# Two-layer trunk: modulated FFNs, latent attention, spatial gate and convolution

A Trainium2 kernel in Tile, and a series of changes to it. Each change is traced through the code, then its result is given.

The kernel keeps the residual stream in `h` and runs a list of jobs for two layers, each with FFN and mixing blocks. Weights are loaded into `raw` tiles and, the ada weights aside, split into high and low parts, and `mm3` or `mm3x` sums three PE products per block into a PSUM bank. `ps` gives the tag `mm` six banks and the tag `sm` two; ACT and DVE evacuate them, and `resid` adds the result to `h`. Norms between blocks run as generators from `chain`, interleaved with matmuls: column sums on PE, a root on ACT, a broadcast matmul, then `split_norm` into `xh` and `xl`. Tile derives the semaphores, while pools and slots decide when a buffer can be reused.

## The inputs

The reference program's inputs, by name, type and shape:

~~~text
x: float32 [1, 256, 1024]
c: float32 [1, 1024]
ctx: float32 [1, 256, 1024]
c_ctx: float32 [1024]
w_ada: float32 [2, 1024, 9216]
b_ada: float32 [2, 9216]
g_ffn1: float32 [2, 1024]
w_ffn1_in: float32 [2, 1024, 5632]
w_ffn1_out: float32 [2, 2816, 1024]
g_mix: float32 [2, 1024]
w_mix_in: float32 [2, 1024, 1952]
g_q_lat: float32 [2, 384]
w_q_up: float32 [2, 384, 768]
g_kv_lat: float32 [2, 256]
w_kv_up: float32 [2, 256, 1024]
g_q_head: float32 [2, 96]
g_k_head: float32 [2, 96]
g_sgu: float32 [2, 4, 64]
w_spatial: float32 [2, 4, 128, 128]
b_spatial: float32 [2, 4, 128]
w_conv: float32 [2, 3, 256]
g_out: float32 [2, 1024]
w_mix_out: float32 [2, 1024, 1024]
g_ffn2: float32 [2, 1024]
w_ffn2_in: float32 [2, 1024, 5632]
w_ffn2_out: float32 [2, 2816, 1024]
~~~

## The kernel

This version passes the check below. Parts that the changes do not touch are left out, as marked.

~~~python
from contextlib import ExitStack
import concourse.bass as bass
import concourse.tile as tile
from concourse import mybir
from concourse._compat import with_exitstack
from concourse.masks import make_identity
F32 = mybir.dt.float32
F32R = mybir.dt.float32r
AF = mybir.ActivationFunctionType
ALU = mybir.AluOpType
AX = mybir.AxisListType
PSUM = bass.MemoryType.PSUM
L = 2
D = 1024
DK = 8
NLAT = 256
NTOK = 512
DFF = 2816
NPAIR = 22
EPS = 1e-6
H = 8
NOPE = 64
ROPE = 32
QK = 96
VD = 64
QL = 384
KVL = 256
QSCALE = QK ** -0.5
LAT = slice(0, 256)
CTX = slice(256, 512)
RAWB = 6
RAWN = 1024
SUBB = 5
SUBN = 1024
VECS = [("b_ada", 72), ("g_ffn1", 8), ("g_mix", 8), ("g_ffn2", 8), ("g_q_lat", 3), ("g_kv_lat", 2),
        ("g_out", 8), ("w_conv", 6), ("gqn", 1), ("gkn", 1), ("b_sp", 4)]
VOFF = {}
# ... lines 38 to 41 left out
NVEC = _o
ROWS = [("gq_pe", 32), ("gq_pp", 32), ("gk_pe", 32), ("gk_pp", 32), ("g_sgu", 256)]
ROFF = {}
# ... lines 45 to 48 left out
NROW = _o
SPARE = "spare"
class Weights:
# ... lines 52 to 78 left out
    def pump(self, preps=None):
        nc = self.nc
        go = True
        left = preps if preps is not None else (0 if self.hold else 1 << 30)
        while go:
            go = False
            while self.dma_i < len(self.raws) and self.dma_i < self.raw_pref + RAWB:
                raw = self.raws[self.dma_i]
                t = self.pool.tile([128, RAWN], F32, tag="raw", name="raw", bufs=RAWB)
                nc.sync.dma_start(out=t[:, 0:raw["n"]], in_=raw["ap"])
                self.raw_t[self.dma_i] = t
                self.dma_i += 1
                go = True
            while left > 0 and self.prep_i < len(self.subs) and self.prep_i < self.sub_pref + SUBB:
                if self.subs[self.prep_i] is None:
                    self.sub_t[self.prep_i] = self._parts(F32)
                    self.prep_i += 1
                    left -= 1
                    continue
                r, (off, n, gains) = self.subs[self.prep_i]
                if r >= self.dma_i:
                    break
                left -= 1
                eng = nc.gpsimd if self.low == "g" or (self.low == "a" and self.prep_i % 2) else nc.vector
                t = self.raw_t[r]
                hi, lo = self._parts()
                step = n // len(gains)
                for i, g in enumerate(gains):
                    a, b = i * step, (i + 1) * step
                    src = t[:, off + a:off + b]
                    if g is None:
                        nc.scalar.activation(hi[:, a:b], src, AF.Copy)
                        eng.tensor_tensor(lo[:, a:b], src, hi[:, a:b].bitcast(F32), ALU.subtract)
                    else:
                        nc.scalar.activation(hi[:, a:b], src, AF.Copy, scale=g())
                        nc.vector.scalar_tensor_tensor(
                            lo[:, a:b], src, g(), hi[:, a:b].bitcast(F32), ALU.mult, ALU.subtract)
                self.sub_t[self.prep_i] = (hi, lo)
                self.prep_i += 1
                self.raw_left[r] -= 1
                if self.raw_left[r] == 0:
                    self._raw_done(r)
                go = True
    def _parts(self, dt=F32R):
        return [self.pool.tile([128, SUBN], dt, tag=t, name=t, bufs=SUBB) for t in ("whi", "wlo")]
    def _raw_done(self, r):
        self.raw_fin[r] = True
        while self.raw_pref < len(self.raws) and self.raw_fin[self.raw_pref]:
            self.raw_pref += 1
    def take(self):
        self.pump()
        i = self.use_i
        self.use_i += 1
        if i not in self.sub_t:
            self.pump(i + 1 - self.prep_i)
        assert i in self.sub_t, f"weight {i} of {len(self.subs)} is not prepared"
        hi, lo = self.sub_t.pop(i)
        return i, hi, lo
    def done(self, i):
        self.sub_fin[i] = True
        while self.sub_pref < len(self.subs) and self.sub_fin[self.sub_pref]:
            self.sub_pref += 1
        self.pump()
    def take_raw(self):
        self.pump()
        r = self.adas[self.ada_i]
        self.ada_i += 1
        assert r in self.raw_t, f"raw {r} is not loaded"
        return r, self.raw_t[r]
    def done_raw(self, r):
        self._raw_done(r)
        self.pump()
@with_exitstack
def hybrid_trunk_kernel(ctx: ExitStack, tc: tile.TileContext, io: dict, out: bass.AP):
    nc = tc.nc
    PE, ACT, DVE, SP = nc.tensor, nc.scalar, nc.vector, nc.sync
    cp = ctx.enter_context(tc.tile_pool(name="const", bufs=1))
    wp = ctx.enter_context(tc.tile_pool(name="w", bufs=1))
    hp = ctx.enter_context(tc.tile_pool(name="h", bufs=1))
    xp = ctx.enter_context(tc.tile_pool(name="x", bufs=1))
    tp = ctx.enter_context(tc.tile_pool(name="t", bufs=1))
    ps = ctx.enter_context(tc.tile_pool(name="ps", bufs=1, space=PSUM))
    ident = cp.tile([128, 128], F32, name="ident")
    ones = cp.tile([128, 128], F32, name="ones")
    epsc = cp.tile([128, 1], F32, name="epsc")
    scr = cp.tile([128, 1], F32, name="scr")
    cs = cp.tile([128, DK, 32], F32, name="cs")
    craw = cp.tile([128, DK, 2], F32, name="craw")
    vec = cp.tile([128, L, NVEC], F32, name="vec")
    trig = cp.tile([128, 2, 2, 32], F32, name="trig")
    mods = cp.tile([128, L, 9, DK, 2], F32, name="mods")
    amod = cp.tile([128, L, 3, DK, 2], F32, name="amod")
    qtab = cp.tile([128, 2, 2, 32], F32, name="qtab")
    ktab = cp.tile([128, 2, 2, 32], F32, name="ktab")
    gqk = cp.tile([128, 1], F32, name="gqk")
    h = hp.tile([128, DK, NTOK], F32, name="h")
    def vcol(l, name, j=0, n=1):
        o, _ = VOFF[name]
        return vec[:, l, o + j:o + j + n]
    def rowv(l, name):
        o, n = ROFF[name]
        return st["row"][:, o:o + n]
    def mm_bank():
        return ps.tile([128, 512], F32, tag="mm", name="mm", bufs=6)
    def tr_bank():
        return mm_bank()
    def sm_bank():
        return ps.tile([128, 512], F32, tag="sm", name="sm", bufs=2)
    def temp(n, tag, bufs=2, dt=F32):
        return tp.tile([128, n], dt, tag=tag, name=tag, bufs=bufs)
    def new_scratch():
        t = tp.tile([128, 4, 256], F32, tag="scratch", name="scratch", bufs=1)
        st["scr"], st["scr_u"], st["scr_d"] = t, 0, 0
        return t
    def scr_u():
        st["scr_u"] ^= 1
        return st["scr"][:, st["scr_u"]]
    def scr_d():
        st["scr_d"] ^= 1
        return st["scr"][:, 2 + st["scr_d"]]
    def preload(func):
        ACT.activation(scr, ones[:, 0:1], func)
    st = {}
    def wspec(ap, n, subs, gains=None):
        off, out_ = 0, []
        for i, m in enumerate(subs):
            out_.append({"ap": ap[:, off:off + m], "n": m, "subs": [(0, m, [None] if gains is None else gains[i])]})
            off += m
        assert off == n
        return out_
    jobs = []
    def job(fn, specs=(), ada=False, lead=2):
        flat = []
        for x in specs:
            flat += x if isinstance(x, list) else [x]
        jobs.append((fn, flat, ada, lead))
    pend = []
    def ada_tile(l, c, t):
        half, part = divmod(t, 4)
        def fn(W):
            r, raw = W.take_raw()
            if part == 0:
                st["ada"] = new_scratch()
            acc = st["ada"][:, :, :].rearrange("p (s q) n -> p s (q n)", s=2)
            for kk in range(2):
                k = 2 * part + kk
                src = raw[:, 512 * kk:512 * kk + 512]
                for s in range(2):
                    cv = cs[:, k, s:s + 1]
                    if k == 0:
                        DVE.tensor_scalar(acc[:, s], src, cv, None, ALU.mult)
                    else:
                        DVE.scalar_tensor_tensor(acc[:, s], src, cv, acc[:, s], ALU.mult, ALU.add)
            W.done_raw(r)
            if part == 3:
                a = st["ada"]
                pend.append([2, lambda: ada_sum(l, c, half, a)])
        return fn
    def ada_sum(l, c, half, acc):
        bank = sm_bank()
        for g in range(4):
            PE.matmul(bank[32 * g:32 * g + 32, 0:256], lhsT=ones[:, 0:32], rhs=acc[:, g], start=True, stop=True,
                      skip_group_check=True)
        sb = temp(512, "sa", 2)
        ACT.activation(sb[:, 0:256], bank[:, 0:256], AF.Copy)
        pend.append([1, lambda: ada_finish(l, c, half, sb)])
    def ada_finish(l, c, half, sb):
        trb = sm_bank()
        for e in range(2):
            PE.transpose(trb[:, 128 * e:128 * e + 128], sb[:, 128 * e:128 * e + 128], ident)
        v = trb[:, 0:256].rearrange("p (e s q m) -> p s q e m", e=2, s=2, q=2)[:, :, :, :, 0]
        ks = slice(4 * half, 4 * half + 4)
        m = mods[:, l, c, ks]
        o, _ = VOFF["b_ada"]
        bias = vec[:, l, o + 8 * c + 4 * half:o + 8 * c + 4 * half + 4].rearrange("p (q e) -> p q e", q=2)
        bias = bias.unsqueeze(1).broadcast_to([128, 2, 2, 2])
        DVE.tensor_tensor(m.rearrange("p (q e) s -> p s q e", q=2), v, bias, ALU.add)
        if c in (1, 4, 7):
            i = c // 3
            g = vcol(l, ("g_ffn1", "g_mix", "g_ffn2")[i], 4 * half, 4).unsqueeze(2).broadcast_to([128, 4, 2])
            DVE.scalar_tensor_tensor(amod[:, l, i, ks], m, 1.0, g, ALU.add, ALU.mult)
        if c in (2, 8):
            DVE.tensor_scalar(m, m, 0.5, None, ALU.mult)
    def ada_spec(l, c, t):
        return {"ap": io["w_ada"][9 * l + c - 2, :, 1024 * t:1024 * t + 1024], "n": 1024, "subs": []}
    ada_queue = []
    def ada_job(lead=4):
        if ada_queue:
            l, c, t = ada_queue.pop(0)
            job(ada_tile(l, c, t), [ada_spec(l, c, t)], ada=True, lead=lead)
    def stats(acc, sl, n):
        fin = stats_a(acc, sl, n)
        return fin()
    def stats_a(acc, sl, n):
        bank = sm_bank()
        nt = (sl.stop - sl.start) // 128
        for i in range(nt):
            PE.matmul(bank[:, i:i + 1], lhsT=acc[:, sl.start + 128 * i:sl.start + 128 * i + 128],
                      rhs=ones[:, 0:1], start=True, stop=True)
        m = temp(2, "st_m", 4)
        r = temp(2, "st_r", 4)
        DVE.tensor_scalar(m, bank[:, 0:nt], 1.0 / n, EPS, ALU.mult, ALU.add)
        ACT.activation(m, m, AF.Sqrt)
        def fin():
            DVE.reciprocal(r, m)
            dg = scr_d()
            for i in range(nt):
                DVE.tensor_scalar(dg[:, 128 * i:128 * i + 128], ident, r[:, i:i + 1], None, ALU.mult)
            return dg
        return fin
    def bcast(dg):
        bank = sm_bank()
        PE.matmul(bank[:, 0:256], lhsT=ones, rhs=dg, start=True, stop=True)
        return bank
    def split_norm(src, dst_h, dst_l, rb, a, b=None, eng=None):
        eng = eng or DVE
        u = scr_u()
        DVE.scalar_tensor_tensor(u, src, a, rb, ALU.mult, ALU.mult)
        if b is None:
            ACT.activation(dst_h, u, AF.Copy)
            return lambda: eng.tensor_tensor(dst_l, u, dst_h.bitcast(F32), ALU.subtract)
        ACT.activation(dst_h, u, AF.Identity, bias=b)
        return lambda: eng.scalar_tensor_tensor(dst_l, u, b, dst_h.bitcast(F32), ALU.add, ALU.subtract)
    st["xh"] = xp.tile([128, DK, NTOK], F32R, name="xh")
    st["xl"] = xp.tile([128, DK, NTOK], F32R, name="xl")
    def mod_chunk(l, i, k, half, rb):
        s = 0 if half is LAT else 1
        return split_norm(h[:, k, half], st["xh"][:, k, half], st["xl"][:, k, half], rb,
                          amod[:, l, i, k, s:s + 1], mods[:, l, 3 * i, k, s:s + 1])
    def staggered(makers):
        last = None
        for m in makers:
            nxt = m()
            if last:
                last()
            last = nxt
            yield
        last()
        yield
    def mm3(bank, wh, wl, xh, xl, first, last):
        PE.matmul(bank, lhsT=wh, rhs=xh, start=first, stop=False)
        PE.matmul(bank, lhsT=wh, rhs=xl, start=False, stop=False)
        PE.matmul(bank, lhsT=wl, rhs=xh, start=False, stop=last)
    def mm3x(bank, xh, xl, wh, wl, first, last):
        PE.matmul(bank, lhsT=xh, rhs=wh, start=first, stop=False)
        PE.matmul(bank, lhsT=xh, rhs=wl, start=False, stop=False)
        PE.matmul(bank, lhsT=xl, rhs=wh, start=False, stop=last)
    def resid(l, gc, j, bank, half, first, last_use=False):
        s = 0 if half is LAT else 1
        w = slice(0, 256)
        src = bank[:, half] if bank.shape[1] == 512 and not isinstance(bank, tuple) else bank
        DVE.scalar_tensor_tensor(h[:, j, half], src, mods[:, l, gc, j, s:s + 1], h[:, j, half], ALU.mult, ALU.add)
        if last_use:
            return
        acc = st["acc"]
        if first:
            ACT.activation(acc[:, half], h[:, j, half], AF.Square)
        else:
            sq = temp(256, "sq", 2)
            ACT.activation(sq, h[:, j, half], AF.Square)
            DVE.tensor_tensor(acc[:, half], acc[:, half], sq, ALU.add)
    def new_acc():
        st["acc"] = tp.tile([128, NTOK], F32, tag="acc", name="acc", bufs=1)
    def chain(l, i, half):
        fin = stats_a(st["acc"], half, D)
        yield
        dg = fin()
        yield
        rb = bcast(dg)[:, 0:256]
        yield
        yield from staggered([lambda k=k: mod_chunk(l, i, k, half, rb) for k in range(DK)])
    def step(gen, n=1):
        for _ in range(n):
            if next(gen, "end") == "end":
                return
    def finish(gen):
        for _ in gen:
            pass
    def ffn(l, which, ntok, tail, first=None):
# ... lines 358 to 360 left out
        def in_spec(m):
            return wspec(wi[l, m], 2048, [1024, 1024])
        def half_mm(bank, sub, sl):
            _, wh, wl = sub
            for k in range(DK):
                mm3(bank[:, sl], wh[:, 128 * k:128 * k + 128], wl[:, 128 * k:128 * k + 128],
                    st["xh"][:, k, sl], st["xl"][:, k, sl], k == 0, k == DK - 1)
        def evac(m, ba, bb):
            n = ntok
            sa = temp(512, "sa", 2)
            ACT.activation(sa[:, 0:n], ba[:, 0:n], AF.Silu)
            DVE.tensor_tensor(sa[:, 0:n], sa[:, 0:n], bb[:, 0:n], ALU.mult)
            ACT.activation(st["gh"][:, m, 0:n], sa[:, 0:n], AF.Copy)
            DVE.tensor_tensor(st["gl"][:, m, 0:n], sa[:, 0:n], st["gh"][:, m, 0:n].bitcast(F32), ALU.subtract)
        def start(W):
            st["gpool"] = ExitStack()
            gp = st["gpool"].enter_context(tc.tile_pool(name=f"g{l}{which}", bufs=1))
            st["gh"] = gp.tile([128, NPAIR, ntok], F32R, name="gh")
            st["gl"] = gp.tile([128, NPAIR, ntok], F32R, name="gl")
        job(start)
        def first_two(W):
            c, cc = st.pop("lat_chain"), st.pop("ctx_chain")
            a0, b0, a1 = W.take(), W.take(), W.take()
            banks = [mm_bank() for _ in range(4)]
            def kmm(ks, sl):
                for k in ks:
                    for bank, (_, wh, wl) in zip(banks, (a0, b0, a1)):
                        mm3(bank[:, sl], wh[:, 128 * k:128 * k + 128], wl[:, 128 * k:128 * k + 128],
                            st["xh"][:, k, sl], st["xl"][:, k, sl], k == 0, k == DK - 1)
            step(c, 2)
            kmm((0, 1), LAT)
            step(cc)
            step(c)
            step(cc)
            step(c)
            kmm((2, 3), LAT)
            step(cc)
            preload(AF.Silu)
            finish(c)
            kmm((4, 5, 6, 7), LAT)
            W.pump(1)
            step(cc, 2)
            b1 = W.take()
            half_mm(banks[3], b1, LAT)
            finish(cc)
            W.hold = False
            half_mm(banks[0], a0, CTX)
            W.done(a0[0])
            half_mm(banks[1], b0, CTX)
            evac(0, banks[0], banks[1])
            W.done(b0[0])
            half_mm(banks[2], a1, CTX)
            W.done(a1[0])
            half_mm(banks[3], b1, CTX)
            evac(1, banks[2], banks[3])
            W.done(b1[0])
            W.low = "v"
        def first_one(W):
            c = st.pop("lat_chain")
            a0, b0 = W.take(), W.take()
            ba, bb = mm_bank(), mm_bank()
            preload(AF.Silu)
            sl = slice(0, ntok)
            step(c)
            for k in range(DK):
                step(c)
                for bank, (_, wh, wl) in ((ba, a0), (bb, b0)):
                    mm3(bank[:, sl], wh[:, 128 * k:128 * k + 128], wl[:, 128 * k:128 * k + 128],
                        st["xh"][:, k, sl], st["xl"][:, k, sl], k == 0, k == DK - 1)
            finish(c)
            W.hold = False
            evac(0, ba, bb)
            W.done(a0[0])
            W.done(b0[0])
            W.low = "a"
        def pair_a(W):
            st["ba"] = mm_bank()
            a = W.take()
            half_mm(st["ba"], a, slice(0, ntok))
            W.done(a[0])
        def pair_b(m):
            def fn(W):
                ba, bb = st["ba"], mm_bank()
                b = W.take()
                half_mm(bb, b, slice(0, ntok))
                W.done(b[0])
                evac(m, ba, bb)
            return fn
# ... lines 449 to 462 left out
        def out_spec(j):
            return wspec(wo[l, j], 2816, [1024, 1024, 768])
        def out_mm(bank, sub, k0, nk, sl, dst=None):
            _, wh, wl = sub
            dst = sl if dst is None else dst
            for kk in range(nk):
                k = k0 + kk
                mm3(bank[:, dst], wh[:, 128 * kk:128 * kk + 128], wl[:, 128 * kk:128 * kk + 128],
                    st["gh"][:, k, sl], st["gl"][:, k, sl], k == 0, k == NPAIR - 1)
# ... lines 472 to 491 left out
        def out_last(W):
# ... lines 493 to 498 left out
            for s, (k0, nk) in zip(subs, parts):
                out_mm(bl, s, k0, nk, LAT)
            resid(l, gc, j, bl, LAT, False)
            def work(i):
                out_mm(bc, subs[i], *parts[i], CTX)
                W.done(subs[i][0])
            tail(W, work, lambda: resid(l, gc, j, bc, CTX, False))
        for j in range(DK - 1 if both else DK):
            for i in range(3):
# ... lines 508 to 512 left out
        def end(W):
            st.pop("gpool").close()
        job(end)
    def boundary(l, i):
        def tail(W, work, res_ctx):
            new_scratch()
            c = chain(l, i, LAT)
            work(0)
            step(c)
            W.pump(1)
            step(c)
            work(1)
            step(c)
            W.pump(1)
            step(c, 2)
            work(2)
            res_ctx()
            W.pump(1)
            st["lat_chain"] = c
            st["ctx_chain"] = chain(l, i, CTX)
        return tail
    def mixing(l):
        full = l == 0
        nq = 4 if full else 2
        NQ = nq * 128
        P = {}
        def open_pools(W):
            P["es"] = ExitStack()
            P["per"] = P["es"].enter_context(tc.tile_pool(name=f"per{l}", bufs=1))
            P["es1"] = ExitStack()
            P["p1"] = P["es1"].enter_context(tc.tile_pool(name=f"pa{l}", bufs=1))
            per, p1 = P["per"], P["p1"]
            P["q_tok"] = per.tile([128, nq, H, QK], F32, name="q_tok")
            P["k_tok"] = per.tile([128, 4, H, QK], F32, name="k_tok")
            P["v"] = per.tile([128, 4, 512], F32, name="v")
            P["rqs"] = per.tile([128, nq, H], F32, name="rqs")
            st["row"] = per.tile([128, NROW], F32, name="row")
            SP.dma_start(out=st["row"], in_=io["row"][:, l])
            P["kvh"] = per.tile([128, 2, NTOK], F32R, name="kvh")
            P["kvl"] = per.tile([128, 2, NTOK], F32R, name="kvl")
            P["qlh"] = p1.tile([128, 3, NQ], F32R, name="qlh")
            P["qll"] = p1.tile([128, 3, NQ], F32R, name="qll")
            P["ltn"] = P["k_tok"][:, :, :, :].rearrange("p t h d -> p (t h d)")
            P["nltn"] = 0
            P["kpe"] = p1.tile([128, 4, ROPE], F32, name="kpe")
            P["guv"] = P["q_tok"][:, :, :, :].rearrange("p t h d -> p (t h d)")[:, 0:512 * nq] \
                .rearrange("p (t n) -> p t n", t=nq)
            P["vnh"] = p1.tile([128, nq, 256], F32R, name="vnh")
            P["vnl"] = p1.tile([128, nq, 256], F32R, name="vnl")
            P["stok"] = P["guv"][:, :, 0:256]
            P["cvo"] = p1.tile([128, 2, NQ], F32, name="cvo")
        job(open_pools)
        def mt(n, tag, bufs=2):
            return P["p1"].tile([128, n], F32, tag=tag, name=tag, bufs=bufs)
        def tok_part(banks, subs, k0, n, tiles, W=None):
            for (i, wh, wl), nk in subs:
                for kk in range(nk):
                    k = k0 + kk
                    c = slice(n * kk, n * kk + n)
                    for bk, t in zip(banks, tiles):
                        ts_ = slice(128 * t, 128 * t + 128)
                        mm3x(bk[:, 0:n], st["xh"][:, k, ts_], st["xl"][:, k, ts_], wh[:, c], wl[:, c],
                             k == 0, k == DK - 1)
                k0 += nk
                if W is not None:
                    W.done(i)
        def tok_mm(subs, n, tiles, release, W):
            banks = [mm_bank() for _ in tiles]
            tok_part(banks, subs, 0, n, tiles, W if release else None)
            return banks
        def rstd_of(ssq, n, w, tag):
            m = temp(w, tag + "m", 2)
            r = temp(w, tag + "r", 2)
            DVE.tensor_scalar(m, ssq, 1.0 / n, EPS, ALU.mult, ALU.add)
            ACT.activation(m, m, AF.Sqrt)
            DVE.reciprocal(r, m)
            return r
        def lat_evac(banks, n, name, kpe_tiles=None):
            ssq = temp(2, "ssq", 2)
            for i, bk in enumerate(banks):
# ... lines 593 to 604 left out
        def lat_tr(names, nk, dh, dl, gain):
            src = sum([P.pop(n) for n in names], [])
            n = 128 * len(src)
            for k in range(nk):
                bk = tr_bank()
                for t, o in enumerate(src):
                    PE.transpose(bk[:, 128 * t:128 * t + 128], o[:, 128 * k:128 * k + 128], ident)
                g = vcol(l, gain, k)
                ACT.activation(dh[:, k], bk[:, 0:n], AF.Copy, scale=g)
                DVE.scalar_tensor_tensor(dl[:, k], bk[:, 0:n], g, dh[:, k].bitcast(F32), ALU.mult, ALU.subtract)
        def kv_tr():
            lat_tr(("kvn0", "kvn1"), 2, P["kvh"], P["kvl"], "g_kv_lat")
        def q_tr():
            lat_tr(("qn0", "qn1")[0:nq // 2], 3, P["qlh"], P["qll"], "g_q_lat")
        kv_spec = [wspec(io["w_kv"][l][:, 0:1728], 1728, [864, 864]), wspec(io["w_kv"][l][:, 1728:2304], 576, [576])]
        q_spec = [wspec(io["w_q"][l][:, 0:1536], 1536, [768, 768]), wspec(io["w_q"][l][:, 1536:3072], 1536, [768, 768])]
        def kv_lat(W):
            c, cc = st.pop("lat_chain"), st.pop("ctx_chain")
            P["kvs"] = list(zip([W.take(), W.take(), W.take()], (3, 3, 2)))
            step(c, 3)
            b = [mm_bank(), mm_bank()]
            tok_part(b, P["kvs"][0:1], 0, 288, (0, 1))
            step(cc)
            step(c)
            step(cc)
            step(c, 1)
            tok_part(b, P["kvs"][1:2], 3, 288, (0, 1))
            step(cc)
            finish(c)
            tok_part(b, P["kvs"][2:3], 6, 288, (0, 1))
            W.pump(2)
            step(cc, 3)
            qs = P["qs"] = [(W.take(), 2) for _ in range(2)]
            qb = P["qb"] = [mm_bank(), mm_bank()]
            tok_part(qb, qs, 0, 384, (0, 1))
            finish(cc)
            W.hold = False
            lat_evac(b, 256, "kvn0", (0, 1))
        job(kv_lat, kv_spec + q_spec[0:1])
        def kv_ctx(W):
            b = tok_mm(P["kvs"], 288, (2, 3), True, W)
            lat_evac(b, 256, "kvn1", (2, 3))
            q2 = [(W.take(), 2) for _ in range(2)]
# ... lines 648 to 655 left out
        if full:
            def q_ctx(W):
                b = tok_mm(P["qs"], 384, (2, 3), True, W)
                lat_evac(b, 384, "qn1")
                kv_tr()
                preload(AF.Gelu_apprx_tanh)
            job(q_ctx)
        def k_prep(W):
            kpe = P["kpe"]
            for tab, a, b in ((qtab, "gq_pe", "gq_pp"), (ktab, "gk_pe", "gk_pp")):
                ga = rowv(l, a).unsqueeze(1).broadcast_to([128, 2, ROPE])
                gb = rowv(l, b).unsqueeze(1).broadcast_to([128, 2, ROPE])
                DVE.tensor_tensor(tab[:, 0], trig[:, 0], ga, ALU.mult)
                DVE.tensor_tensor(tab[:, 1], trig[:, 1], gb, ALU.mult)
            DVE.tensor_tensor(gqk, vcol(l, "gqn"), vcol(l, "gkn"), ALU.mult)
            P["pss"] = per_t = P["per"].tile([128, 4], F32, name="pss")
            for t in range(4):
                jk = mt(ROPE, "kj", 2)
                ACT.activation(jk, kpe[:, t], AF.Square, accum_out=per_t[:, t:t + 1])
            kr = P["kr"] = P["p1"].tile([128, 4, ROPE], F32, name="kr")
            t2 = mt(64, "kt2", 1)
            v2 = t2[:, :].rearrange("p (t a b c) -> p t a b c", t=2, a=2, b=2)
# ... lines 678 to 681 left out
            DVE.tensor_tensor(kr[:, 0:2], kpe[:, 0:2], ktab[:, 0], ALU.mult)
            DVE.tensor_tensor(kr[:, 0:2], kr[:, 0:2], t2[:, :].rearrange("p (t e) -> p t e", t=2), ALU.add)
            DVE.tensor_tensor(kr[:, 2:4], kpe[:, 2:4],
                              rowv(l, "gk_pe").unsqueeze(1).broadcast_to([128, 2, ROPE]), ALU.mult)
        job(k_prep)
        uv_spec = [wspec(io["w_uv"][l][:, 2048 * i:2048 * i + 2048], 2048, [1024, 1024]) for i in range(2)]
        def uv_evac(banks, tiles):
            for bk, t in zip(banks, tiles):
                ACT.activation(P["guv"][:, t], bk, AF.Gelu_apprx_tanh)
        def v_norm(tiles):
            for t in tiles:
                v = P["guv"][:, t, 256:512]
# ... lines 694 to 705 left out
        def uv_lat(W):
            P["uvs"] = [(W.take(), 2) for _ in range(4)]
            b = tok_mm(P["uvs"], 512, (0, 1), not full, W)
            uv_evac(b, (0, 1))
            if not full:
                kv_tr()
                q_tr()
                preload(AF.Sqrt)
                v_norm((0, 1))
        job(uv_lat, uv_spec)
        if full:
            def uv_ctx(W):
                b = tok_mm(P["uvs"], 512, (2, 3), True, W)
                uv_evac(b, (2, 3))
                q_tr()
                preload(AF.Sqrt)
                v_norm((0, 1, 2, 3))
            job(uv_ctx)
        def conv_block(i):
            blk, kind = divmod(i, 3)
            def fn(W):
# ... lines 727 to 737 left out
                elif kind == 1:
                    z = P["z"] = P["p1"].tile([128, 2, 258], F32, tag="z", name="z", bufs=1)
# ... lines 740 to 786 left out
        def y_sg(W):
            yh, yl = st["xh"], st["xl"]
            for c in range(2):
                bk = tr_bank()
                for t in range(nq):
                    PE.transpose(bk[:, 128 * t:128 * t + 128], P["stok"][:, t, 128 * c:128 * c + 128], ident)
                g = vcol(l, "g_out", 4 + c)
                ACT.activation(yh[:, 4 + c, 0:NQ], bk[:, 0:NQ], AF.Copy, scale=g)
                DVE.scalar_tensor_tensor(yl[:, 4 + c, 0:NQ], bk[:, 0:NQ], g, yh[:, 4 + c, 0:NQ].bitcast(F32),
                                         ALU.mult, ALU.subtract)
        def halves():
            return (LAT, CTX) if full else (LAT,)
        def y_cv_stats(W):
            new_scratch()
            P["cdg"] = [stats(P["cacc"], s, 256) for s in halves()]
        def y_cv(W):
            yh, yl = st["xh"], st["xl"]
            for s, dg in zip(halves(), P["cdg"]):
                rb = bcast(dg)
                finish(staggered([lambda c=c: split_norm(P["cvo"][:, c, s], yh[:, 6 + c, s], yl[:, 6 + c, s],
                                                         rb[:, 0:256], vcol(l, "g_out", 6 + c), eng=nc.gpsimd if c else None)
                                  for c in range(2)]))
# ... lines 809 to 811 left out
        def k_up(W):
# ... lines 813 to 815 left out
            for t in range(4):
# ... lines 817 to 827 left out
                ACT.activation(m, m, AF.Sqrt, bias=epsc)
                def fin(t=t, bk=bk, m=m, r=r):
                    DVE.reciprocal(r, m)
                    kt = P["k_tok"][:, t]
                    rb = r[:, :].unsqueeze(2)
                    DVE.tensor_tensor(kt[:, :, 0:NOPE], bk[:, :].rearrange("p (h d) -> p h d", h=H),
                                      rb.broadcast_to([128, H, NOPE]), ALU.mult)
                    nc.gpsimd.tensor_tensor(kt[:, :, NOPE:QK], P["kr"][:, t].unsqueeze(1).broadcast_to([128, H, ROPE]),
                                            rb.broadcast_to([128, H, ROPE]), ALU.mult)
# ... lines 837 to 850 left out
                def evac(t=t, bk=bk):
                    if t % 2:
                        DVE.tensor_copy(P["v"][:, t], bk)
                    else:
                        ACT.activation(P["v"][:, t], bk, AF.Copy)
# ... lines 856 to 858 left out
        def q_up(W):
            subs = [W.take() for _ in range(3)]
            last = None
            for t in range(nq):
# ... lines 863 to 884 left out
                G = nc.gpsimd
# ... lines 886 to 895 left out
                else:
                    G.tensor_tensor(pe, pe, rowv(l, "gq_pe").unsqueeze(1).broadcast_to([128, H, ROPE]), ALU.mult)
                def fin(t=t, m=m, r=r):
                    DVE.reciprocal(r, m)
                    DVE.tensor_scalar(P["rqs"][:, t], r, QSCALE, None, ALU.mult)
# ... lines 901 to 910 left out
        def close_p1(W):
            P.pop("es1").close()
            P["es2"] = ExitStack()
            P["p2"] = P["es2"].enter_context(tc.tile_pool(name=f"pb{l}", bufs=1))
            P["at"] = P["p2"].tile([128, 4, NQ], F32, name="at")
            new_acc()
            P["aacc"] = st["acc"][:, 0:NQ]
        job(close_p1)
        def A(n):
            p2 = P["p2"]
            res, highs, lows = [], [], []
            for nm, src, nt in (("q", P["q_tok"], nq), ("k", P["k_tok"], 4)):
# ... lines 923 to 926 left out
                th = p2.tile([128, 512], F32R, tag=nm + "Th", name=nm + "Th", bufs=2)
                tl = p2.tile([128, 512], F32R, tag=nm + "Tl", name=nm + "Tl", bufs=2)
# ... lines 929 to 940 left out
        def B(n, lows):
# ... lines 942 to 949 left out
            for s in streams:
# ... lines 951 to 956 left out
                for i in range(2):
                    qs = slice(128 * (s + i), 128 * (s + i) + 128)
                    mm3x(views[s][i], qh[0:QK, qs], ql[0:QK, qs], kh[0:QK, ks], kl[0:QK, ks], True, True)
            def bias(s):
                DVE.scalar_tensor_tensor(nb[:, s:s + 2], mx[:, s:s + 2], -1.0, P["rqs"][:, s:s + 2, n],
                                         ALU.mult, ALU.mult)
# ... lines 963 to 969 left out
            def exps(s):
                nk = 512 if s == 0 else 256
                for i in range(2):
                    p = p2.tile([128, nk], F32, tag=f"p{s}{i}", name=f"p{s}", bufs=2)
                    ACT.activation(p, views[s][i], AF.Exp, bias=nb[:, s + i:s + i + 1],
                                   scale=P["rqs"][:, s + i, n:n + 1], accum_out=sm[:, s + i:s + i + 1])
                    probs.append(p)
            def norm(s):
                nk = 512 if s == 0 else 256
                DVE.reciprocal(rs[:, s:s + 2], sm[:, s:s + 2])
                for i in range(2):
                    nc.gpsimd.tensor_tensor(probs[s + i], probs[s + i], rs[:, s + i:s + i + 1].broadcast_to([128, nk]),
                                            ALU.mult)
# ... lines 983 to 988 left out
        def C(n):
# ... lines 990 to 992 left out
            for gi, (s, k0) in enumerate(groups):
# ... lines 994 to 999 left out
                if n % 3 < 2:
                    ph = P["p2"].tile([128, 512], F32, tag=f"pt{n % 3}{gi}", name="pt", bufs=1)
# ... lines 1002 to 1020 left out
            def evac():
                DVE.tensor_copy(P["at"][:, j, qs], bk[:, 0:256])
            def squares():
                if j == 0:
                    ACT.activation(P["aacc"][:, qs], P["at"][:, 0, qs], AF.Square)
                else:
                    sq = temp(256, "sq", 2)
                    ACT.activation(sq, P["at"][:, j, qs], AF.Square)
                    nc.gpsimd.tensor_tensor(P["aacc"][:, qs], P["aacc"][:, qs], sq, ALU.add)
            return evac, squares
        def att(i):
            def fn(W):
# ... lines 1033 to 1071 left out
                if i > H:
                    P["mo"].append(W.take())
                    mo_begin()
                if i == H + 3:
                    if full:
                        P["late"][0].extend(Dv((i - 5) // 2, 2, sm_bank()))
                    for f in P.pop("late")[0]:
                        f()
                    W.done(P.pop("spare")[0])
            return fn
        def mo_spec(j):
            return [wspec(io["w_mo"][l, j], 1024, [1024])]
        def mo_mm(bank, sub, ks, sl, first, last):
            _, wh, wl = sub
            for k in ks:
                mm3(bank[:, sl], wh[:, 128 * k:128 * k + 128], wl[:, 128 * k:128 * k + 128],
                    st["xh"][:, k, sl], st["xl"][:, k, sl], first and k == ks[0], last and k == ks[-1])
        SC, AT = (4, 5, 6, 7), (0, 1, 2, 3)
        sl = slice(0, NQ)
        def mo_begin():
            j = len(P["mo"]) - 1
            P["mob"].append(mm_bank())
            mo_mm(P["mob"][j], P["mo"][j], SC, sl, True, False)
        P["mob"], P["mo"] = [], []
        for i in range(H + 4):
            job(att(i), vu_spec + [SPARE] if i == 0 else mo_spec(i - H - 1) if i > H else [])
        def mo_head(W):
            yh, yl = st["xh"], st["xl"]
            subs, banks = P["mo"], P["mob"]
            new_scratch()
            dgs = [stats(P["aacc"], s, 512) for s in halves()]
            rbs = [bcast(dg) for dg in dgs]
            finish(staggered([lambda c=c, s=s, rb=rb: split_norm(
                P["at"][:, c, s], yh[:, c, s], yl[:, c, s], rb[:, 0:256], vcol(l, "g_out", c), eng=nc.gpsimd if c % 2 else None)
                for c in range(4) for s, rb in zip(halves(), rbs)]))
            new_acc()
            for j in range(3):
                W.hold = False
                mo_mm(banks[j], subs[j], AT, sl, False, True)
                W.done(subs[j][0])
                for s in halves():
                    resid(l, 5, j, banks[j], s, j == 0)
        job(mo_head)
        def mo_block(j):
            def fn(W):
                s = W.take()
                bank = mm_bank()
                mo_mm(bank, s, SC + AT, sl, True, True)
                W.done(s[0])
                for hf in halves():
                    resid(l, 5, j, bank, hf, False)
            return fn
        for j in range(3, 6):
            job(mo_block(j), mo_spec(j))
        def mo_last(W):
# ... lines 1127 to 1133 left out
            if full:
                bc = [mm_bank(), mm_bank()]
                def work(i):
                    if i == 0:
                        mo_mm(bc[0], subs[0], SC + AT, CTX, True, True)
                        W.done(subs[0][0])
                        resid(l, 5, 6, bc[0], CTX, False)
                    elif i == 1:
                        mo_mm(bc[1], subs[1], SC, CTX, True, False)
                    else:
                        mo_mm(bc[1], subs[1], AT, CTX, False, True)
                        W.done(subs[1][0])
                boundary(l, 2)(W, work, lambda: resid(l, 5, 7, bc[1], CTX, False))
            else:
                W.done(subs[0][0])
                W.done(subs[1][0])
                new_scratch()
                c = chain(l, 2, LAT)
                step(c, 3)
                st["lat_chain"] = c
            P.pop("es2").close()
            P.pop("es").close()
        job(mo_last, mo_spec(6) + mo_spec(7))
    def ada0_spec(j):
        return [{"ap": io["w_ada0"][j][:, 1024 * i:1024 * i + 1024], "n": 1024, "subs": []} for i in range(2)]
    def init(W):
        SP.dma_start(out=craw, in_=io["cc"])
        for k in range(0, DK, 2):
            SP.dma_start(out=h[:, k:k + 2], in_=io["h"][:, k:k + 2])
        SP.dma_start(out=vec, in_=io["vec"])
        W.hold = True
        W.pump()
        DVE.memset(ones, 1.0)
        make_identity(nc, ident)
        DVE.memset(cs, 0.0)
        DVE.memset(epsc, EPS)
        preload(AF.Silu)
        ACT.activation(cs[:, :, 0:2], craw, AF.Silu)
        ACT.dma_start(out=trig, in_=io["trig"])
        preload(AF.Sqrt)
        new_acc()
        acc = st["acc"]
        new_scratch()
        with tc.tile_pool(name="ini", bufs=1) as ip:
            sq = ip.tile([128, DK, 512], F32, name="sqi")
            for k in range(DK):
                ACT.activation(sq[:, k], h[:, k], AF.Square)
                if k:
                    DVE.tensor_tensor(acc, sq[:, 0] if k == 1 else acc, sq[:, k], ALU.add)
        bank = mm_bank()
        for i in range(40):
            PE.matmul(bank[:, 128 * (i % 4):128 * (i % 4) + 128], lhsT=ones, rhs=ones, start=True, stop=True)
        bank = sm_bank()
        for t in range(4):
# ... lines 1188 to 1203 left out
    def first_blocks(in_spec, evac, half_mm):
# ... lines 1205 to 1207 left out
        def ada0(W, j):
# ... lines 1209 to 1218 left out
            return sb
        def ada0_fin(j, sb):
            trb = sm_bank()
            for e in range(2):
# ... lines 1223 to 1240 left out
            def mm_k(i, k):
                _, wh, wl = subs[i]
                mm3(banks[i], wh[:, 128 * k:128 * k + 128], wl[:, 128 * k:128 * k + 128],
                    st["xh"][:, k], st["xl"][:, k], k == 0, k == DK - 1)
            def chunk(k):
                ada0_fin(k, sbs.pop(k))
                finish(staggered([lambda s=s: mod_chunk(0, 0, k, s, rbs[:, s]) for s in (LAT, CTX)]))
# ... lines 1248 to 1312 left out
    with tc.manual_schedule():
        W = Weights(nc, wp, raws)
# ... lines 1315 to 1325 left out
def _layout(i):
# ... lines 1327 to 1329 left out
    def cols(v):
        v = v.reshape(L, -1, 128)
        return np.transpose(v, (2, 0, 1))
    def blocks(w, n):
        a, kk, nn = w.shape
        return np.transpose(w.reshape(a, kk // 128, 128, nn // n, n), (0, 3, 2, 1, 4))
    def flat(w):
        a, kk, nn = w.shape
        return np.transpose(w.reshape(a, kk // 128, 128, nn), (0, 2, 1, 3)).reshape(a, 128, -1)
# ... lines 1339 to 1374 left out
    def swap(g):
        return g.reshape(L, 2, 2, 8)[:, :, ::-1, :].reshape(L, ROPE)
# ... lines 1377 to 1384 left out
    sign = np.tile(np.repeat(np.array([-1.0, 1.0], np.float32), 8), 2)
# ... lines 1386 to 1388 left out
def kernel(**inputs):
# ... lines 1390 to 1396 left out
    for name, a in _layout(inputs).items():
        arrays[f"in_{name}"] = a
        aps[name] = nc.dram_tensor(f"in_{name}", a.shape, _mybir.dt.from_np(a.dtype), kind="ExternalInput").ap()
    out = nc.dram_tensor("out_0", (128, DK, NLAT), F32, kind="ExternalOutput").ap()
# ... lines 1401 to 1406 left out
~~~

## The check

Each version is built for the chip and then run in the instruction-level simulator with its race detector on. The run must end, and the outputs must be finite and agree with the reference within bounds. A version can fail by a data race (a PSUM bank conflict among them), a semaphore race, a deadlock, NaN or inf, wrong values, a read of memory that it has not written, or a refusal by the build. The simulator fills memory that was never written with NaN and refuses most reads of bytes that still belong to an earlier tile. Tile gives a tile its slot at its first write; tiles of one tag take their slots in the order in which the code first writes them, while other ready work may be reordered; a deadlock over slots is found when the kernel is built.

## Change 1, to the kernel above

~~~diff
--- before.py
+++ after.py
@@ -162,6 +162,7 @@
     ones = cp.tile([128, 128], F32, name="ones")
     epsc = cp.tile([128, 1], F32, name="epsc")
     scr = cp.tile([128, 1], F32, name="scr")
+    fold = cp.tile([128, 32], F32, name="fold")
     cs = cp.tile([128, DK, 32], F32, name="cs")
     craw = cp.tile([128, DK, 2], F32, name="craw")
     vec = cp.tile([128, L, NVEC], F32, name="vec")
@@ -231,28 +232,27 @@
                         DVE.scalar_tensor_tensor(acc[:, s], src, cv, acc[:, s], ALU.mult, ALU.add)
             W.done_raw(r)
             if part == 3:
-                a = st["ada"]
-                pend.append([2, lambda: ada_sum(l, c, half, a)])
+                ada_sum(l, c, half, st["ada"])
         return fn
     def ada_sum(l, c, half, acc):
+        a = acc[:, :, :].rearrange("p (s q) n -> p s (q n)", s=2)
+        red = temp(32, "red", 2)
+        for s in range(2):
+            t = sm_bank()
+            DVE.transpose(t, a[:, s])
+            DVE.tensor_reduce(red[:, 16 * s:16 * s + 16], t[:, :].rearrange("p (b i) -> p b i", i=32), AX.X, ALU.add)
+        pend.append([1, lambda: ada_finish(l, c, half, red)])
+    def ada_finish(l, c, half, red):
         bank = sm_bank()
+        v = red[:, :].rearrange("p (s k g) -> p g s k", s=2, g=4)
         for g in range(4):
-            PE.matmul(bank[32 * g:32 * g + 32, 0:256], lhsT=ones[:, 0:32], rhs=acc[:, g], start=True, stop=True,
+            PE.matmul(bank[32 * g:32 * g + 32, 0:8], lhsT=fold, rhs=v[:, g], start=True, stop=True,
                       skip_group_check=True)
-        sb = temp(512, "sa", 2)
-        ACT.activation(sb[:, 0:256], bank[:, 0:256], AF.Copy)
-        pend.append([1, lambda: ada_finish(l, c, half, sb)])
-    def ada_finish(l, c, half, sb):
-        trb = sm_bank()
-        for e in range(2):
-            PE.transpose(trb[:, 128 * e:128 * e + 128], sb[:, 128 * e:128 * e + 128], ident)
-        v = trb[:, 0:256].rearrange("p (e s q m) -> p s q e m", e=2, s=2, q=2)[:, :, :, :, 0]
         ks = slice(4 * half, 4 * half + 4)
         m = mods[:, l, c, ks]
         o, _ = VOFF["b_ada"]
-        bias = vec[:, l, o + 8 * c + 4 * half:o + 8 * c + 4 * half + 4].rearrange("p (q e) -> p q e", q=2)
-        bias = bias.unsqueeze(1).broadcast_to([128, 2, 2, 2])
-        DVE.tensor_tensor(m.rearrange("p (q e) s -> p s q e", q=2), v, bias, ALU.add)
+        bias = vec[:, l, o + 8 * c + 4 * half:o + 8 * c + 4 * half + 4].unsqueeze(1).broadcast_to([128, 2, 4])
+        DVE.tensor_tensor(m.rearrange("p k s -> p s k"), bank[:, 0:8].rearrange("p (s k) -> p s k", s=2), bias, ALU.add)
         if c in (1, 4, 7):
             i = c // 3
             g = vcol(l, ("g_ffn1", "g_mix", "g_ffn2")[i], 4 * half, 4).unsqueeze(2).broadcast_to([128, 4, 2])
@@ -1165,6 +1165,7 @@
         W.pump()
         DVE.memset(ones, 1.0)
         make_identity(nc, ident)
+        DVE.tensor_reduce(fold, ident[:, :].rearrange("p (r j) -> p j r", r=4), AX.X, ALU.add)
         DVE.memset(cs, 0.0)
         DVE.memset(epsc, EPS)
         preload(AF.Silu)
~~~

The change replaces the ones-matmul column sums of the ada path with a DVE block transpose and reduce into `red`, folded across quadrants by a matmul with `fold`, and calls `ada_sum` without the delay. Two things are to be checked: whether `fold` and the view of `red` deliver each sum to its partition and column of `mods`, and whether the `sm` slots that `ada_sum` takes become free in issue order.

`DVE.transpose(t, a[:, s])` turns 32 by 32 blocks, as the Trainium skill's VectorE page states, so after the reduce `red[32b+i, 16s+c]` holds block b's sum of column 32c+i. With c = 4k+g that is column 128k+32g+i, and `"p (s k g) -> p g s k"` selects the eight sums of one g. `fold[p, j]` adds four identity columns and is 1 where p mod 32 equals j. The matmul therefore adds the four blocks and writes partition 32g+i, column 4s+k. The bias add puts it in `mods` at chunk k, side s, so each sum reaches its place.

Each `t` is written by `DVE.transpose` and read by the `DVE.tensor_reduce` behind it, on one FIFO queue. One free `sm` slot thus serves both in turn. `scratch` has `bufs=1`; both transposes now precede, on DVE, the `DVE.tensor_scalar` that first writes the next one. The `sm` slots that `ada_sum` takes and the `scratch` slot become free in issue order.

Verdict: it passes the check.

Result: the version passed the check.

## Change 2, to the kernel above

~~~diff
--- before.py
+++ after.py
@@ -266,11 +266,12 @@
         if ada_queue:
             l, c, t = ada_queue.pop(0)
             job(ada_tile(l, c, t), [ada_spec(l, c, t)], ada=True, lead=lead)
-    def stats(acc, sl, n):
-        fin = stats_a(acc, sl, n)
+    def stats(acc, sl, n, fills=0):
+        fin = stats_a(acc, sl, n, fills)
         return fin()
-    def stats_a(acc, sl, n):
+    def stats_a(acc, sl, n, fills=0):
         bank = sm_bank()
+        fill(bank, fills)
         nt = (sl.stop - sl.start) // 128
         for i in range(nt):
             PE.matmul(bank[:, i:i + 1], lhsT=acc[:, sl.start + 128 * i:sl.start + 128 * i + 128],
@@ -286,8 +287,12 @@
                 DVE.tensor_scalar(dg[:, 128 * i:128 * i + 128], ident, r[:, i:i + 1], None, ALU.mult)
             return dg
         return fin
-    def bcast(dg):
+    def fill(bank, n, c=384):
+        for _ in range(n):
+            PE.matmul(bank[:, c:c + 128], lhsT=ones, rhs=ones, start=False, stop=True, skip_group_check=True)
+    def bcast(dg, fills=0):
         bank = sm_bank()
+        fill(bank, fills)
         PE.matmul(bank[:, 0:256], lhsT=ones, rhs=dg, start=True, stop=True)
         return bank
     def split_norm(src, dst_h, dst_l, rb, a, b=None, eng=None):
@@ -339,12 +344,12 @@
             DVE.tensor_tensor(acc[:, half], acc[:, half], sq, ALU.add)
     def new_acc():
         st["acc"] = tp.tile([128, NTOK], F32, tag="acc", name="acc", bufs=1)
-    def chain(l, i, half):
-        fin = stats_a(st["acc"], half, D)
+    def chain(l, i, half, fills=(0, 0)):
+        fin = stats_a(st["acc"], half, D, fills[0])
         yield
         dg = fin()
         yield
-        rb = bcast(dg)[:, 0:256]
+        rb = bcast(dg, fills[1])[:, 0:256]
         yield
         yield from staggered([lambda k=k: mod_chunk(l, i, k, half, rb) for k in range(DK)])
     def step(gen, n=1):
@@ -382,18 +387,19 @@
             c, cc = st.pop("lat_chain"), st.pop("ctx_chain")
             a0, b0, a1 = W.take(), W.take(), W.take()
             banks = [mm_bank() for _ in range(4)]
-            def kmm(ks, sl):
+            def kmm(ks, sl, fills=0):
                 for k in ks:
+                    fill(banks[3], fills)
                     for bank, (_, wh, wl) in zip(banks, (a0, b0, a1)):
                         mm3(bank[:, sl], wh[:, 128 * k:128 * k + 128], wl[:, 128 * k:128 * k + 128],
                             st["xh"][:, k, sl], st["xl"][:, k, sl], k == 0, k == DK - 1)
             step(c, 2)
-            kmm((0, 1), LAT)
+            kmm((0, 1), LAT, 2)
             step(cc)
             step(c)
             step(cc)
             step(c)
-            kmm((2, 3), LAT)
+            kmm((2, 3), LAT, 1)
             step(cc)
             preload(AF.Silu)
             finish(c)
@@ -424,6 +430,7 @@
             step(c)
             for k in range(DK):
                 step(c)
+                fill(bb, 2)
                 for bank, (_, wh, wl) in ((ba, a0), (bb, b0)):
                     mm3(bank[:, sl], wh[:, 128 * k:128 * k + 128], wl[:, 128 * k:128 * k + 128],
                         st["xh"][:, k, sl], st["xl"][:, k, sl], k == 0, k == DK - 1)
@@ -516,7 +523,7 @@
     def boundary(l, i):
         def tail(W, work, res_ctx):
             new_scratch()
-            c = chain(l, i, LAT)
+            c = chain(l, i, LAT, (0, 3 if i == 2 else 0))
             work(0)
             step(c)
             W.pump(1)
@@ -564,11 +571,12 @@
         job(open_pools)
         def mt(n, tag, bufs=2):
             return P["p1"].tile([128, n], F32, tag=tag, name=tag, bufs=bufs)
-        def tok_part(banks, subs, k0, n, tiles, W=None):
+        def tok_part(banks, subs, k0, n, tiles, W=None, fills=0):
             for (i, wh, wl), nk in subs:
                 for kk in range(nk):
                     k = k0 + kk
                     c = slice(n * kk, n * kk + n)
+                    fill(banks[0], fills)
                     for bk, t in zip(banks, tiles):
                         ts_ = slice(128 * t, 128 * t + 128)
                         mm3x(bk[:, 0:n], st["xh"][:, k, ts_], st["xl"][:, k, ts_], wh[:, c], wl[:, c],
@@ -623,12 +631,12 @@
             P["kvs"] = list(zip([W.take(), W.take(), W.take()], (3, 3, 2)))
             step(c, 3)
             b = [mm_bank(), mm_bank()]
-            tok_part(b, P["kvs"][0:1], 0, 288, (0, 1))
+            tok_part(b, P["kvs"][0:1], 0, 288, (0, 1), fills=3)
             step(cc)
             step(c)
             step(cc)
             step(c, 1)
-            tok_part(b, P["kvs"][1:2], 3, 288, (0, 1))
+            tok_part(b, P["kvs"][1:2], 3, 288, (0, 1), fills=1)
             step(cc)
             finish(c)
             tok_part(b, P["kvs"][2:3], 6, 288, (0, 1))
@@ -1081,9 +1089,11 @@
             return fn
         def mo_spec(j):
             return [wspec(io["w_mo"][l, j], 1024, [1024])]
-        def mo_mm(bank, sub, ks, sl, first, last):
+        def mo_mm(bank, sub, ks, sl, first, last, fills=None):
             _, wh, wl = sub
             for k in ks:
+                if fills:
+                    fill(fills, 4 if k == ks[0] else 2)
                 mm3(bank[:, sl], wh[:, 128 * k:128 * k + 128], wl[:, 128 * k:128 * k + 128],
                     st["xh"][:, k, sl], st["xl"][:, k, sl], first and k == ks[0], last and k == ks[-1])
         SC, AT = (4, 5, 6, 7), (0, 1, 2, 3)
@@ -1099,15 +1109,16 @@
             yh, yl = st["xh"], st["xl"]
             subs, banks = P["mo"], P["mob"]
             new_scratch()
-            dgs = [stats(P["aacc"], s, 512) for s in halves()]
-            rbs = [bcast(dg) for dg in dgs]
+            dgs = [stats(P["aacc"], s, 512, 4) for s in halves()]
+            rbs = [bcast(dg, 3) for dg in dgs]
             finish(staggered([lambda c=c, s=s, rb=rb: split_norm(
                 P["at"][:, c, s], yh[:, c, s], yl[:, c, s], rb[:, 0:256], vcol(l, "g_out", c), eng=nc.gpsimd if c % 2 else None)
                 for c in range(4) for s, rb in zip(halves(), rbs)]))
             new_acc()
+            spare = mm_bank()
             for j in range(3):
                 W.hold = False
-                mo_mm(banks[j], subs[j], AT, sl, False, True)
+                mo_mm(banks[j], subs[j], AT, sl, False, True, spare if j == 0 else None)
                 W.done(subs[j][0])
                 for s in halves():
                     resid(l, 5, j, banks[j], s, j == 0)
@@ -1148,7 +1159,7 @@
                 W.done(subs[0][0])
                 W.done(subs[1][0])
                 new_scratch()
-                c = chain(l, 2, LAT)
+                c = chain(l, 2, LAT, (5, 5))
                 step(c, 3)
                 st["lat_chain"] = c
             P.pop("es2").close()
~~~

The change adds a helper `fill` that issues extra ones-by-ones matmuls with `start=False` into columns 384 to 511 of banks around the norm chains and early projections. Two things are to be checked: whether each `fill` may accumulate into columns that its tile has not yet started, and whether the sums open in `bb` and `b[0]` keep their written-bits and values across the fills.

`kv_lat` takes `b = [mm_bank(), mm_bank()]` and calls `tok_part` with `fills=3`. At `kk` = 0 `fill(banks[0], fills)` stands ahead of every `mm3x`, so it makes the first write to `b[0]`, in columns 384 to 511. The `start=True` matmuls of `b[0]` come later and cover `bk[:, 0:n]`, columns 0 to 287. A matmul with `start=False` adds where the written-bit is set, and the Trainium skill's PSUM page says that the bits belong to physical PSUM. The FFN pairs ahead, two banks each, have gone round the six slots. The fill therefore reads bytes of the slot's earlier `mm` tile.

The sum in `b[0]` lies in columns 0 to 287, and the sum in `bb` covers the 256 tokens of `lat_chain`. `start=False` clears no bits, so both sums keep bits and values. On a chip the junk in columns 384 to 511 of `b[0]` would lie outside the sum; only the simulator's rule is broken, at the first fill of `kv_lat`.

Verdict: it reads memory that it has not written, or goes out of bounds.

Result: the version read memory that it had not written, or went out of bounds.

~~~text
RuntimeError: Attempt to read data for psum tensor mm_3224 (id: 100) accessed memory that's potentially conflicting with
  - mm_2597 (line 182, id: 88)
~~~

## Change 3, to the kernel above

This one passes the check and is taken as given; a later change starts from it.

~~~diff
--- before.py
+++ after.py
@@ -266,11 +266,12 @@
         if ada_queue:
             l, c, t = ada_queue.pop(0)
             job(ada_tile(l, c, t), [ada_spec(l, c, t)], ada=True, lead=lead)
-    def stats(acc, sl, n):
-        fin = stats_a(acc, sl, n)
+    def stats(acc, sl, n, fills=0):
+        fin = stats_a(acc, sl, n, fills)
         return fin()
-    def stats_a(acc, sl, n):
+    def stats_a(acc, sl, n, fills=0):
         bank = sm_bank()
+        fill(bank, fills)
         nt = (sl.stop - sl.start) // 128
         for i in range(nt):
             PE.matmul(bank[:, i:i + 1], lhsT=acc[:, sl.start + 128 * i:sl.start + 128 * i + 128],
@@ -286,8 +287,12 @@
                 DVE.tensor_scalar(dg[:, 128 * i:128 * i + 128], ident, r[:, i:i + 1], None, ALU.mult)
             return dg
         return fin
-    def bcast(dg):
+    def fill(bank, n, c=384):
+        for _ in range(n):
+            PE.matmul(bank[:, c:c + 128], lhsT=ones, rhs=ones, start=True, stop=True, skip_group_check=True)
+    def bcast(dg, fills=0):
         bank = sm_bank()
+        fill(bank, fills)
         PE.matmul(bank[:, 0:256], lhsT=ones, rhs=dg, start=True, stop=True)
         return bank
     def split_norm(src, dst_h, dst_l, rb, a, b=None, eng=None):
@@ -339,12 +344,12 @@
             DVE.tensor_tensor(acc[:, half], acc[:, half], sq, ALU.add)
     def new_acc():
         st["acc"] = tp.tile([128, NTOK], F32, tag="acc", name="acc", bufs=1)
-    def chain(l, i, half):
-        fin = stats_a(st["acc"], half, D)
+    def chain(l, i, half, fills=(0, 0)):
+        fin = stats_a(st["acc"], half, D, fills[0])
         yield
         dg = fin()
         yield
-        rb = bcast(dg)[:, 0:256]
+        rb = bcast(dg, fills[1])[:, 0:256]
         yield
         yield from staggered([lambda k=k: mod_chunk(l, i, k, half, rb) for k in range(DK)])
     def step(gen, n=1):
@@ -382,18 +387,19 @@
             c, cc = st.pop("lat_chain"), st.pop("ctx_chain")
             a0, b0, a1 = W.take(), W.take(), W.take()
             banks = [mm_bank() for _ in range(4)]
-            def kmm(ks, sl):
+            def kmm(ks, sl, fills=0):
                 for k in ks:
+                    fill(banks[3], fills)
                     for bank, (_, wh, wl) in zip(banks, (a0, b0, a1)):
                         mm3(bank[:, sl], wh[:, 128 * k:128 * k + 128], wl[:, 128 * k:128 * k + 128],
                             st["xh"][:, k, sl], st["xl"][:, k, sl], k == 0, k == DK - 1)
             step(c, 2)
-            kmm((0, 1), LAT)
+            kmm((0, 1), LAT, 2)
             step(cc)
             step(c)
             step(cc)
             step(c)
-            kmm((2, 3), LAT)
+            kmm((2, 3), LAT, 1)
             step(cc)
             preload(AF.Silu)
             finish(c)
@@ -418,12 +424,13 @@
         def first_one(W):
             c = st.pop("lat_chain")
             a0, b0 = W.take(), W.take()
-            ba, bb = mm_bank(), mm_bank()
+            ba, bb, spare = mm_bank(), mm_bank(), mm_bank()
             preload(AF.Silu)
             sl = slice(0, ntok)
             step(c)
             for k in range(DK):
                 step(c)
+                fill(spare, 2)
                 for bank, (_, wh, wl) in ((ba, a0), (bb, b0)):
                     mm3(bank[:, sl], wh[:, 128 * k:128 * k + 128], wl[:, 128 * k:128 * k + 128],
                         st["xh"][:, k, sl], st["xl"][:, k, sl], k == 0, k == DK - 1)
@@ -516,7 +523,7 @@
     def boundary(l, i):
         def tail(W, work, res_ctx):
             new_scratch()
-            c = chain(l, i, LAT)
+            c = chain(l, i, LAT, (0, 3 if i == 2 else 0))
             work(0)
             step(c)
             W.pump(1)
@@ -564,7 +571,7 @@
         job(open_pools)
         def mt(n, tag, bufs=2):
             return P["p1"].tile([128, n], F32, tag=tag, name=tag, bufs=bufs)
-        def tok_part(banks, subs, k0, n, tiles, W=None):
+        def tok_part(banks, subs, k0, n, tiles, W=None, fills=None):
             for (i, wh, wl), nk in subs:
                 for kk in range(nk):
                     k = k0 + kk
@@ -668,7 +675,7 @@
                 DVE.tensor_tensor(tab[:, 0], trig[:, 0], ga, ALU.mult)
                 DVE.tensor_tensor(tab[:, 1], trig[:, 1], gb, ALU.mult)
             DVE.tensor_tensor(gqk, vcol(l, "gqn"), vcol(l, "gkn"), ALU.mult)
-            P["pss"] = per_t = P["per"].tile([128, 4], F32, name="pss")
+            P["pss"] = per_t = P["p1"].tile([128, 4], F32, name="pss")
             for t in range(4):
                 jk = mt(ROPE, "kj", 2)
                 ACT.activation(jk, kpe[:, t], AF.Square, accum_out=per_t[:, t:t + 1])
@@ -1081,9 +1088,11 @@
             return fn
         def mo_spec(j):
             return [wspec(io["w_mo"][l, j], 1024, [1024])]
-        def mo_mm(bank, sub, ks, sl, first, last):
+        def mo_mm(bank, sub, ks, sl, first, last, fills=None):
             _, wh, wl = sub
             for k in ks:
+                if fills:
+                    fill(fills, 4 if k == ks[0] else 2)
                 mm3(bank[:, sl], wh[:, 128 * k:128 * k + 128], wl[:, 128 * k:128 * k + 128],
                     st["xh"][:, k, sl], st["xl"][:, k, sl], first and k == ks[0], last and k == ks[-1])
         SC, AT = (4, 5, 6, 7), (0, 1, 2, 3)
@@ -1099,15 +1108,16 @@
             yh, yl = st["xh"], st["xl"]
             subs, banks = P["mo"], P["mob"]
             new_scratch()
-            dgs = [stats(P["aacc"], s, 512) for s in halves()]
-            rbs = [bcast(dg) for dg in dgs]
+            dgs = [stats(P["aacc"], s, 512, 4) for s in halves()]
+            rbs = [bcast(dg, 3) for dg in dgs]
             finish(staggered([lambda c=c, s=s, rb=rb: split_norm(
                 P["at"][:, c, s], yh[:, c, s], yl[:, c, s], rb[:, 0:256], vcol(l, "g_out", c), eng=nc.gpsimd if c % 2 else None)
                 for c in range(4) for s, rb in zip(halves(), rbs)]))
             new_acc()
+            spare = mm_bank()
             for j in range(3):
                 W.hold = False
-                mo_mm(banks[j], subs[j], AT, sl, False, True)
+                mo_mm(banks[j], subs[j], AT, sl, False, True, spare if j == 0 else None)
                 W.done(subs[j][0])
                 for s in halves():
                     resid(l, 5, j, banks[j], s, j == 0)
@@ -1148,7 +1158,7 @@
                 W.done(subs[0][0])
                 W.done(subs[1][0])
                 new_scratch()
-                c = chain(l, 2, LAT)
+                c = chain(l, 2, LAT, (5, 5))
                 step(c, 3)
                 st["lat_chain"] = c
             P.pop("es2").close()
~~~

## Change 4, on top of change 3

~~~diff
--- before.py
+++ after.py
@@ -576,6 +576,8 @@
                 for kk in range(nk):
                     k = k0 + kk
                     c = slice(n * kk, n * kk + n)
+                    if fills:
+                        fill(*fills)
                     for bk, t in zip(banks, tiles):
                         ts_ = slice(128 * t, 128 * t + 128)
                         mm3x(bk[:, 0:n], st["xh"][:, k, ts_], st["xl"][:, k, ts_], wh[:, c], wl[:, c],
@@ -630,12 +632,13 @@
             P["kvs"] = list(zip([W.take(), W.take(), W.take()], (3, 3, 2)))
             step(c, 3)
             b = [mm_bank(), mm_bank()]
-            tok_part(b, P["kvs"][0:1], 0, 288, (0, 1))
+            spare = mm_bank()
+            tok_part(b, P["kvs"][0:1], 0, 288, (0, 1), fills=(spare, 3))
             step(cc)
             step(c)
             step(cc)
             step(c, 1)
-            tok_part(b, P["kvs"][1:2], 3, 288, (0, 1))
+            tok_part(b, P["kvs"][1:2], 3, 288, (0, 1), fills=(spare, 1))
             step(cc)
             finish(c)
             tok_part(b, P["kvs"][2:3], 6, 288, (0, 1))
@@ -675,7 +678,7 @@
                 DVE.tensor_tensor(tab[:, 0], trig[:, 0], ga, ALU.mult)
                 DVE.tensor_tensor(tab[:, 1], trig[:, 1], gb, ALU.mult)
             DVE.tensor_tensor(gqk, vcol(l, "gqn"), vcol(l, "gkn"), ALU.mult)
-            P["pss"] = per_t = P["p1"].tile([128, 4], F32, name="pss")
+            P["pss"] = per_t = P["per"].tile([128, 4], F32, name="pss")
             for t in range(4):
                 jk = mt(ROPE, "kj", 2)
                 ACT.activation(jk, kpe[:, t], AF.Square, accum_out=per_t[:, t:t + 1])
~~~

The change makes `tok_part` issue fill matmuls into a `spare` bank that `kv_lat` newly takes, and moves `pss` back to the `per` pool. Two things are to be checked: whether the six `mm` slots cover `b`, `spare`, `qb` and any banks still live in `kv_lat`, and whether `per` has room for `pss` and outlives its last read.

`kv_lat` takes two tiles in `b`, one `spare` and later two in `qb`: five of the six `mm` slots. `fill(*fills)` stands ahead of `mm3x`, so `spare` is written first, nine times over `P["kvs"][0:1]` and three times over `P["kvs"][1:2]`. All twelve are PE matmuls with `start=True`, and their results are not needed, so `spare` is released after the last of them, before `qb` is written. Banks of the preceding FFN are read by `resid`, issued ahead of this job. Each `mm` tile is 512 fp32 values, one whole bank, so a fill clears no bits of the sums open in `b`. The six slots suffice.

`pss` is `[128, 4]` F32, 16 bytes a partition. The kernel takes this same tile from `per` beside the same SBUF tiles, and the fills add only PSUM, so there is room. `P` is local to `mixing`, so readers of `P["pss"]` are its jobs; `per` closes with `P.pop("es").close()` at the end of the last one, `mo_last`. The tile outlives them.

Verdict: it passes the check.

Result: the version passed the check.

## Change 5, on top of change 4

~~~diff
--- before.py
+++ after.py
@@ -430,7 +430,7 @@
             step(c)
             for k in range(DK):
                 step(c)
-                fill(spare, 2)
+                fill(bb, 2)
                 for bank, (_, wh, wl) in ((ba, a0), (bb, b0)):
                     mm3(bank[:, sl], wh[:, 128 * k:128 * k + 128], wl[:, 128 * k:128 * k + 128],
                         st["xh"][:, k, sl], st["xl"][:, k, sl], k == 0, k == DK - 1)
~~~

The change points the two fill matmuls per `k` in `first_one` at `bb` in place of `spare`, which is still requested from `mm_bank`. Two things are to be checked: whether the requested but unwritten `spare` leaves the `mm` slot order sound, and whether the sum in `bb[:, sl]` keeps its written-bits across each `fill` until `k == DK - 1`.

`ba, bb, spare = mm_bank(), mm_bank(), mm_bank()` still names three tiles, but the loop now touches only `ba` and `bb`. Tile gives a slot at the first write, so `spare` takes none, and `bb` and `ba` use two of the six. The slot order is sound.

For each `k` the loop issues `fill(bb, 2)` and then `mm3` on `ba` and on `bb`, with `start` only at `k == 0`. The fill has `start=True` and writes 128 partitions of columns 384 to 511. By the Trainium skill's PSUM page such a matmul clears the written-bits of the whole 2 KiB bank in the quadrants it writes, and `bb` is exactly one bank. At `k` = 1 the first matmul of `mm3` therefore finds the bits of `bb[:, sl]` clear and overwrites the products of `k` = 0. This repeats up to `k` = 7, so `bb` keeps 128 of 1024 terms while `ba` keeps all. `evac(0, ba, bb)` multiplies the two, and pair 0 of `gh` and `gl` is wrong.

Verdict: it gives wrong values.

Result: the version gave wrong values.

~~~text
output 0 (1, 256, 1024): relative error 7.601e-02 (under 2e-2 is asked for); farthest at (0, 18, 954): 58.69101333618164 for 35.73069763183594
~~~

## Change 6, on top of change 4

~~~diff
--- before.py
+++ after.py
@@ -289,7 +289,7 @@
         return fin
     def fill(bank, n, c=384):
         for _ in range(n):
-            PE.matmul(bank[:, c:c + 128], lhsT=ones, rhs=ones, start=True, stop=True, skip_group_check=True)
+            PE.matmul(bank[:, c:c + 128], lhsT=ones, rhs=ones, start=False, stop=True, skip_group_check=True)
     def bcast(dg, fills=0):
         bank = sm_bank()
         fill(bank, fills)
~~~

The change makes the matmuls in `fill` use `start=False` where they used `start=True`. Two things are to be checked: whether a `fill` that is the first write to columns 384 to 511 of a `spare` or `sm` tile may accumulate there, and whether `half_mm` on `banks[3]` over `CTX` overwrites what the fills left before `evac` reads it.

`kv_lat` takes `spare = mm_bank()`, and `tok_part` with `fills=(spare, 3)` runs `fill(*fills)` ahead of its first `mm3x`. The matmuls aimed at `spare` are these fills, so columns 384 to 511 get their first write from one with `start=False`. Such a matmul adds wherever the bank's written-bit is set, which makes it a read of its destination. The FFN pairs ahead, two `mm_bank()` tiles each, have gone round the six slots, so the bytes and bits there are those of an earlier `mm` tile. The chain stepped just before belongs to `g_mix`, `i` = 1, and carries fills `(0, 0)`, so in the mixing block this fill comes ahead of those into `sm` tiles.

In `first_two`, `half_mm(banks[3], b1, CTX)` has `start=True` at `k == 0` and overwrites columns 256 to 511 before `evac` reads them, so the fills leave nothing there. `spare` feeds no result either, so a chip would not be harmed; the simulator refuses the read of `spare` in `kv_lat`.

Verdict: it reads memory that it has not written, or goes out of bounds.

Result: the version read memory that it had not written, or went out of bounds.

~~~text
RuntimeError: Attempt to read data for psum tensor mm_3226 (id: 102) accessed memory that's potentially conflicting with
  - mm_2597 (line 182, id: 88)
~~~
